# A change to a kernel

A Trainium2 kernel in raw Bass. Each change is traced through the code before it is run; then its result is given, and at the end why.

## The inputs

From the reference program:

~~~python
D_MODEL = 1024
BATCH = 1
SEQ = 256
DEPTH = 2
N_MIXERS = 2
N_META = 16
GDN_HEADS = 8
GDN_HEAD_DIM = 128
GDN_WIDTH = GDN_HEADS * GDN_HEAD_DIM
GDN_CONV = 4
CHUNK = 64
META_PAD = (-N_META) % CHUNK
SC_WIDTH = D_MODEL
SC_CONV = 3
D_FF = 2816
FFN_CONV = 3
N_LAYERS_A = (DEPTH + 1) // 2
N_LAYERS_B = DEPTH // 2
ALPHA = (2.0 * DEPTH) ** 0.25
BETA_INIT = (8.0 * DEPTH) ** -0.25
LN_EPS = 1e-5
RMS_EPS = 1e-6
L2_EPS = 1e-6
DEPTH_2 = 1
FOURIER_GROUPS = 4
FOURIER_WIDTH = D_MODEL // 2
FOURIER_GROUP_DIM = FOURIER_WIDTH // FOURIER_GROUPS
MLA_HEADS = 8
QK_NOPE_DIM = 64
QK_ROPE_DIM = 32
V_HEAD_DIM = (D_MODEL // 2) // MLA_HEADS
Q_LORA_RANK = 384
KV_LORA_RANK = 256
Q_BLOCK = 128
ROPE_THETA = 10000.0
NORM_EPS = 1e-6
N_ADA = 9
W_IN_COLS = FOURIER_WIDTH + Q_LORA_RANK + KV_LORA_RANK + QK_ROPE_DIM + 2 * D_MODEL
SPLIT_1 = FOURIER_WIDTH
SPLIT_2 = SPLIT_1 + Q_LORA_RANK
SPLIT_3 = SPLIT_2 + KV_LORA_RANK
SPLIT_4 = SPLIT_3 + QK_ROPE_DIM
_drawn_inputs = setup_inputs
def setup_inputs(seed=0):
    out = dict(first_inputs(seed))
    for name, value in second_inputs(seed + 1).items():
        if name != "x":
            out[name + "_2"] = value
    return out
def setup_inputs(seed=0):
    import zlib
    import numpy as np
    out = dict(_drawn_inputs(seed))
    spreads = {}
    factors = {'a_norm': 8.0,
     'ada_b_2': 4.644,
     'ffn1_norm_2': 8.0,
     'mix_norm_2': 8.0,
     'q_norm_2': 8.0,
     'w_q_up_2': 8.0,
     'kv_norm_2': 8.0,
     'w_kv_up_2': 4.573,
     'w_mla_out_2': 4.599,
     'ffn2_norm_2': 64.0,
     'final_norm_2': 8.847}
    for name, (base, spread) in spreads.items():
        noise = np.random.default_rng([zlib.crc32(name.encode()), seed]).standard_normal(out[name].shape)
        drawn = base * np.exp(spread * noise) if base else spread * noise
        out[name] = __import__('jax').numpy.asarray(drawn.astype(out[name].dtype))
    for name, factor in factors.items():
        out[name] = (out[name] * factor).astype(out[name].dtype)
    return out
~~~

## The kernel

This version passes the check below. Parts that the changes do not touch are left out, as marked.

~~~python
from contextlib import ExitStack
import numpy as np
import concourse.bass as bass
from concourse import mybir
F32 = mybir.dt.float32
F32R = mybir.dt.float32r
I32 = mybir.dt.int32
ALU = mybir.AluOpType
ACT = mybir.ActivationFunctionType
AX = mybir.AxisListType
P = 128
D = 1024
KT = D // P
SEQ = 256
META = 16
TOK = SEQ + META
D_FF = 2816
FT = D_FF // P
HEADS = 8
# ... lines 20 to 23 left out
LN_EPS, RMS_EPS, L2_EPS, NORM_EPS = 1e-5, 1e-6, 1e-6, 1e-6
# ... lines 25 to 28 left out
N_A = 262
N_F0 = 260
N_B = 258
N_F1 = 256
SLOTS = 4
# ... lines 34 to 38 left out
        self.name, self.first, self.units, self.blocks = name, first, units, blocks
def plan():
    first, out = 0, []
    for name, units, blocks in [
        ("a_in", 32, KT), ("a_out", 8, KT), ("up0", 2 * FT, KT), ("down0", 16, SLOT_BLOCKS),
        ("b_cx", 16, KT), ("b_gate", 8, KT), ("b_out", 8, KT), ("up1", 2 * FT, KT), ("down1", 16, SLOT_BLOCKS),
        ("up2", 2 * FT, KT), ("down2", 16, SLOT_BLOCKS), ("mix", 48, KT),
        ("up3", 2 * FT, KT), ("down3", 16, SLOT_BLOCKS),
    ]:
# ... lines 48 to 50 left out
PHASES = plan()
PH = {p.name: p for p in PHASES}
UNITS = PHASES[-1].first + PHASES[-1].units
BLOCKS_AFTER = {p.name: q.blocks for p, q in zip(PHASES, PHASES[1:])}
ADA_OPS = 9 * KT
ADA_AT = {"up0": 0, "down0": FT, "b_cx": FT + 16, "b_gate": FT + 24, "up1": FT + 28}
CONV_AT = {"up0": 0, "b_cx": FT, "up1": FT + KT}
GATE_AT = {"up0": 0, "up1": FT, "up2": 2 * FT, "up3": 3 * FT}
LATE_AT = {"up2": 0, "up3": FT}
# ... lines 60 to 66 stand in the diff
X_LAT, X_UF, X_GA, X_Q, X_K, X_V, X_GB, X_GC, X_FO, X_MO, X_OUT = 1, 6, 10, 14, 17, 19, 20, 28, 32, 36, 40
RHS_AT = {"x": 0, "gdn": 8, "ln0": 16, "ln1": 24, "ln2": 32, "rms0": 40, "rms1": 48, "rms2": 56}
C_IDENT, C_MEAN, C_ONES, C_CAUSAL, C_CAUSAL_META, C_SAME_META, C_LEVEL = range(7)
C_PAIR = C_LEVEL
N_CONST = C_LEVEL + LEVELS
_at = 0
def _place(n):
    global _at
    _at += n
    return _at - n
V_ACONV = _place(24 * 4)
V_FCONV = _place(2 * FT * 3)
V_BCONV = _place(KT * 3)
V_LN = _place(8 * KT)
V_ANORM = _place(1)
# ... lines 82 to 88 stand in the diff
V_KVN = _place(2)
V_INVF = _place(1)
V_SIGN = _place(1)
N_VEC = _at
def build(nc, io):
    ctx = ExitStack()
    with ctx:
        sem = lambda name: ctx.enter_context(nc.semaphore(name))
        base = (nc.sbuf_base + 63) // 32 * 32
        spot = [base]
        def at(name, shape, dt, offset):
            return nc.alloc_sbuf_tensor_at(name, shape, dt, offset=offset)
        def new(name, shape, dt=F32):
            size = int(np.prod(shape[1:])) * 4
            spot[0] += (size + 31) // 32 * 32
            return at(name, shape, dt, spot[0] - (size + 31) // 32 * 32)
# ... lines 105 to 107 left out
        hf = new("hf", [P, KT, TOK])
        xb_at = spot[0]
        xb = new("xb", [P, KT, TOK])
        hhi = new("hhi", [P, KT, TOK], F32R)
        hlo_at = spot[0]
        hlo = new("hlo", [P, KT, TOK], F32R)
        sqb = at("sqb", [P, KT, TOK], F32, hlo_at)
# ... lines 115 to 121 stand in the diff
        ab = new("ab", [P, 2, TOK])
        sb = new("sb", [P, 2, TOK])
        cm = new("cm", [P, N_CONST, P])
        vec = new("vec", [P, N_VEC])
        small = new("small", [P, 512])
# ... lines 127 to 129 left out
        spot[0] = arena
# ... lines 131 to 148 left out
        spot[0] = arena
# ... lines 150 to 166 left out
        spot[0] = arena + SEQ * 4
# ... lines 168 to 174 left out
        ps = [ctx.enter_context(nc.psum_tensor(f"ps{i}", [P, 512], F32)) for i in range(8)]
        raw_loaded = [sem(f"raw_loaded{s}") for s in range(SLOTS)]
        hi_split = sem("hi_split")
        lo_split = sem("lo_split")
# ... lines 179 to 184 stand in the diff
        f_tap, f_conv, f_gate, hid_hi, hid_ready = sem("f_tap"), sem("f_conv"), sem("f_gate"), sem("hid_hi"), sem("hid_ready")
        mean_mm, xc_ready, sq_ready, var_mm, y_ready, hf_ready = (sem(n) for n in ("mean_mm", "xc_ready", "sq_ready", "var_mm", "y_ready", "hf_ready"))
        sum_ready, guess_ready, eps_ready = sem("sum_ready"), sem("guess_ready"), sem("eps_ready")
# ... lines 188 to 194 stand in the diff
            return vec[:, i:i + 1] if isinstance(i, int) else vec[:, bass.ds(i, 1)]
        mm_ab, ab_ready, mm_gate, g_dve, g_act, gl_ready, mm_cum = (sem(n) for n in ("mm_ab", "ab_ready", "mm_gate", "g_dve", "g_act", "gl_ready", "mm_cum"))
        sq_gdn, mm_norm, cols_ready, d_diff, d_exp, m_ready = (sem(n) for n in ("sq_gdn", "mm_norm", "cols_ready", "d_diff", "d_exp", "m_ready"))
# ... lines 198 to 204 stand in the diff
        ld_dft, ang_ready, cs_ready, y_hi, y_lo = (sem(n) for n in ("ld_dft", "ang_ready", "cs_ready", "y_hi", "y_lo"))
        c_ready, b_tap = sem("c_ready"), sem("b_tap")
        ogb = at("ogb", [P, HEADS, N_A], F32, arena)
# ... lines 208 to 211 left out
        def eps_of(eps):
            c = 316 + (eps == RMS_EPS)
            return small[:, c:c + 1]
# ... lines 215 to 220 left out
        def a_of(i):
            return lambda m: small[:, 72 + KT * i + m:73 + KT * i + m]
        def sh_of(i):
            return lambda m: small[:, 3 * KT * i + m:3 * KT * i + m + 1]
# ... lines 225 to 229 left out
        def split_hi(act, t, s, blocks):
            if not blocks:
                return
            act.wait_ge(raw_loaded[s], t * 16 + 16)
            if not isinstance(t, int) or t:
                act.wait_ge(unit_done, t * SLOTS + (s + 1 - SLOTS))
            nc.scalar.activation(whi[:, s, 0:blocks * P], raw[:, s, 0:blocks * P], ACT.Copy).then_inc(hi_split, 1)
        def split_lo(dve, t, s, blocks):
            if not blocks:
                return
            dve.wait_ge(hi_split, t * SLOTS + (s + 1))
            nc.vector.tensor_tensor(wlo[:, s, 0:blocks * P], raw[:, s, 0:blocks * P],
                                    whi[:, s, 0:blocks * P], ALU.subtract).then_inc(lo_split, 1)
        def steps(eng, phase, body):
            t0, n = phase.first // SLOTS, phase.units // SLOTS
            after = BLOCKS_AFTER.get(phase.name, 0)
            whole = n if after == phase.blocks else n - 1
            with eng.Fori(0, whole) as i:
                body(i + t0, i, phase.blocks)
            if whole < n:
                body(n - 1 + t0, n - 1, after)
        def bcast(row, n):
            return row.unsqueeze(1).to_broadcast([P, n, row.shape[-1]])
        class Steps:
# ... lines 254 to 259 left out
            def after(self, n=None):
                self.eng.wait_ge(self.s, self.n if n is None else n)
        block = ctx.enter_context(nc.Block())
        @block.sync
        def _(sp):
# ... lines 265 to 274 left out
            for p in PHASES:
                t0, n = p.first // SLOTS, p.units // SLOTS
# ... lines 277 to 283 left out
            for m in range(KT):
                sp.wait_ge(y_ready, Y_AT[7] + m + 1)
                sp.dma_start(io["out"][:, m, :], outb[:, m, :]).then_inc(out_done, 16)
            sp.wait_ge(out_done, 16 * KT)
        @block.gpsimd
        def _(pool):
            for g, (b0, n) in enumerate(GROUPS):
                pool.wait_ge(mm_cb, g + 1)
# ... lines 292 to 305 stand in the diff
        def _(act):
            mine = Steps(act, act_step)
            def rhs_round(version, k, src, n):
# ... lines 309 to 409 left out
            def act_hidden(name, n, taps=None):
                def body(t, i, blocks):
                    for p in range(2):
# ... lines 413 to 415 left out
                        if taps is not None:
# ... lines 417 to 420 left out
                            nc.scalar.activation(sb[:, p, 0:n], tb[:, p, 0:n], ACT.Silu).then_inc(f_gate, 1)
                        else:
                            nc.scalar.activation(sb[:, p, 0:n], ps[s0][:, 0:n], ACT.Silu).then_inc(f_gate, 1)
# ... lines 424 to 426 left out
                        nc.scalar.activation(ahi[:, j, 0:n], ab[:, p, 0:n], ACT.Copy).then_inc(hid_hi, 1)
                steps(act, PH[name], body)
            def act_before_ln(i, name, n):
# ... lines 430 to 436 stand in the diff
                        act.wait_ge(sq_sum, i * (KT - 1) + max(2, m - 1))
                    nc.scalar.activation(ab[:, m % 2, 0:n], xb[:, m, 0:n], ACT.Square).then_inc(sq_ready, 1)
                done = 0
                for u in range(phase.units):
                    if u == phase.units - 1:
# ... lines 442 to 447 stand in the diff
                            done += 1
            def act_norm(i, n, eps, shift, version=None):
# ... lines 450 to 457 stand in the diff
                    for m in range(KT):
                        act.wait_ge(y_ready, Y_AT[i] + m + 1)
                        nc.scalar.activation(hhi[:, m, 0:n], xb[:, m, 0:n], ACT.Identity, bias=shift(m)).then_inc(rhs_hi, 1)
                if i < 4:
                    for m in range(KT):
                        act.wait_ge(y_ready, Y_AT[i] + m + 1)
                        nc.scalar.activation(hf[:, m, 0:n], xb[:, m, 0:n], ACT.Identity, bias=shift(m)).then_inc(hf_ready, 1)
            def act_ln(i, n, version=None):
                act_norm(i, n, LN_EPS, ln_shift(i), version)
            def act_late_norm(i, which, version, ready, squares, left):
                for m in range(KT):
# ... lines 469 to 471 left out
                    nc.scalar.activation(hhi[:, m, 0:SEQ], hf[:, m, 0:SEQ], ACT.Copy, scale=a_of(which)(m)).then_inc(rhs_hi, 1)
                for m in left:
                    nc.scalar.activation(squares[:, m, 0:SEQ], hf[:, m, 0:SEQ], ACT.Square).then_inc(sq_ready, 1)
# ... lines 475 to 480 stand in the diff
                        s0, s1 = 2 * p, 2 * p + 1
                        j = i * 2 + p
                        split_hi(act, t + 1, s0, blocks)
                        act.wait_ge(late_g, j + (LATE_AT[name] + 1))
                        nc.scalar.activation(sb[:, p, 0:SEQ], tb[:, p, 0:SEQ], ACT.Silu, bias=small[:, 302 + p:303 + p]).then_inc(f_gate, 1)
                        split_hi(act, t + 1, s1, blocks)
                        act.wait_ge(tiles_read, t * SLOTS + (SLOTS + s0 + 2))
                        nc.scalar.activation(ahi[:, j, 0:SEQ], ab[:, p, 0:SEQ], ACT.Copy).then_inc(hid_hi, 1)
                steps(act, PH[name], body)
# ... lines 490 to 503 stand in the diff
            act_before_ln(1, "down0", N_F0)
            act_ln(1, N_F0, "ln1")
            def b_cx(t, i, blocks):
                for p in range(2):
                    act.wait_ge(unit_done, t * SLOTS + (2 * p + 1))
                    act.wait_ge(tiles_read, t * SLOTS + (2 * p + SLOTS))
                    nc.scalar.activation(tb[:, p, 0:N_F0], ps[2 * p][:, 0:N_F0], ACT.Copy).then_inc(f_tap, 1)
# ... lines 511 to 590 left out
            for h in range(HEADS + 2):
                if h < HEADS:
# ... lines 593 to 595 left out
                    for c in range(2):
                        last = nc.scalar.activation(pr[:, h % 2, c, :], ps[4 + h % 2][:, c * SEQ:(c + 1) * SEQ], ACT.Exp,
                                                    scale=SM_SCALE, bias=small[:, 112 + 2 * h + c:113 + 2 * h + c],
                                                    accum_out=small[:, 128 + 2 * h + c:129 + 2 * h + c])
# ... lines 600 to 610 left out
                if h >= 2:
                    g = h - 2
                    half = slice((g % 2) * 64, (g % 2) * 64 + 64)
# ... lines 614 to 637 left out
        def _(dve):
            mine = Steps(dve, dve_step)
            def step(instruction):
                mine(instruction)
                mine.after()
# ... lines 643 to 821 left out
            for g in (4, 0, 1, 2, 3):
# ... lines 823 to 830 left out
                else:
                    for h in (2 * g, 2 * g + 1):
                        nc.vector.scalar_tensor_tensor(
                            ogb[:, h, 6:N_A].rearrange("p (c t) -> p c t", t=P), bn[:, 2 * h:2 * h + 2, :], col(V_ANORM),
                            zs[:, h, 6:N_A].rearrange("p (c t) -> p c t", t=P), ALU.mult, ALU.mult).then_inc(og_ready, 1)
            d_z(U_Z + 7)
            for h in range(HEADS):
# ... lines 838 to 846 stand in the diff
                t0, k, after, raw_tiles = phase.first // SLOTS, phase.units // SLOTS, BLOCKS_AFTER[name], RAW_TILES[name]
                shift, squares = tb[:, 0, 0:n], sb[:, 0, 0:n]
                x_of = lambda m: xb[:, m, 0:n]
                h_of = lambda m: hf[:, m, off:off + n]
# ... lines 851 to 857 stand in the diff
                        dve.wait_ge(sum_ready, SUMS_AT[norm] + m)
                    nc.vector.tensor_tensor(sums[:, 0:n], x_of(0) if m == 1 else sums[:, 0:n], x_of(m), ALU.add).then_inc(sum_ready, 2 if m == 1 else 1)
                def square_up(m):
                    dve.wait_ge(sq_ready, norm * KT + m + 1)
                    if m > 1:
                        dve.wait_ge(sq_sum, norm * (KT - 1) + m)
                    if m:
                        nc.vector.tensor_tensor(squares, ab[:, 0, 0:n] if m == 1 else squares, ab[:, m % 2, 0:n], ALU.add).then_inc(sq_sum, 2 if m == 1 else 1)
# ... lines 866 to 904 left out
            def dve_hidden(name, n, taps=None):
                def body(t, i, blocks):
                    for p in range(2):
# ... lines 908 to 919 left out
                        dve.wait_ge(unit_done, t * SLOTS + (s1 + 1))
# ... lines 921 to 925 left out
                        nc.vector.tensor_tensor(alo[:, j, 0:n], ab[:, p, 0:n], ahi[:, j, 0:n], ALU.subtract).then_inc(hid_ready, 1)
                        split_lo(dve, t + 1, s1, blocks)
                steps(dve, PH[name], body)
# ... lines 929 to 945 stand in the diff
                if i < 4:
                    step(nc.vector.tensor_tensor(v_, v_, t_, ALU.mult))
                else:
# ... lines 949 to 957 stand in the diff
                        dve.wait_ge(rhs_hi, RHS_AT[version] + m + 1)
                        nc.vector.scalar_tensor_tensor(hlo[:, m, 0:n], xb[:, m, 0:n], shift(m), hhi[:, m, 0:n],
                                                       ALU.add, ALU.subtract).then_inc(rhs_ready, 1)
                if meanwhile:
                    meanwhile()
            def dve_ln(i, n, version=None, meanwhile=None):
                dve_norm(i, n, xb, LN_EPS, ln_gain(i), ln_shift(i), version, meanwhile=meanwhile)
            for i in range(4):
                mine(nc.vector.tensor_scalar(vec[:, V_LN + 2 * i * KT:V_LN + (2 * i + 1) * KT], vec[:, V_LN + 2 * i * KT:V_LN + (2 * i + 1) * KT],
# ... lines 967 to 976 stand in the diff
            for j in range(2):
                dve_ada(ADA_AT["b_cx"] - 2 + j, j)
            def b_cx(t, i, blocks):
                for p in range(2):
# ... lines 981 to 983 left out
                    dve.wait_ge(unit_done, t * SLOTS + (2 * p + 2))
                    nc.vector.tensor_tensor(tb[:, p, 0:N_F0], tb[:, p, 0:N_F0], ps[2 * p + 1][:, 0:N_F0], ALU.mult).then_inc(f_conv, 1)
# ... lines 986 to 1009 left out
            rest_of_splits = dve_residual(2, "b_out", N_B, N_F0 - N_B)
            dve_ln(2, N_B, "ln2", meanwhile=rest_of_splits)
            dve_hidden("up1", N_F1, V_FCONV + FT * 3)
            rest_of_splits = dve_residual(3, "down1", N_F1, N_B - N_F1)
            dve_ln(3, N_F1, meanwhile=rest_of_splits)
            MIX = PH["mix"]
            M0 = MIX.first // SLOTS
            def mix_splits(u, k=1):
                for v in range(u, u + k):
# ... lines 1019 to 1026 stand in the diff
            mine(nc.vector.tensor_scalar(small[:, 72 + KT:72 + 2 * KT], small[:, 72 + KT:72 + 2 * KT], -0.5, None, ALU.mult))
            for g in (2, 8):
                last = nc.vector.tensor_scalar(small[:, g * KT:(g + 1) * KT], small[:, g * KT:(g + 1) * KT], 0.5, None, ALU.mult)
                if g == 2:
                    mine(last)
            last.then_inc(mods_ready, 1)
            dve.wait_ge(mods_ready, 1)
            def gated_residual(t, i, blocks, per, gate, squares=None):
                for s in range(0, SLOTS, per):
                    m = i * (SLOTS // per) + s // per
                    dve.wait_ge(unit_done, t * SLOTS + (s + per))
                    nc.vector.scalar_tensor_tensor(hf[:, m, 0:SEQ], ps[s][:, 0:SEQ], small[:, bass.ds(m + gate * KT, 1)],
                                                   hf[:, m, 0:SEQ], ALU.mult, ALU.add).then_inc(tiles_read, per)
                    for j in range(per):
                        split_lo(dve, t + 1, s + j, blocks)
                    if squares is not None and (squares != 6 or m < KT - 1):
                        add_squares(squares, m)
            def add_squares(norm, m):
                dve.wait_ge(sq_ready, m + (norm * KT + 1))
# ... lines 1046 to 1053 stand in the diff
                    if m == 0:
                        nc.vector.tensor_tensor(hlo[:, :, SEQ:N_SH], shifts(which), hhi[:, :, SEQ:N_SH], ALU.subtract)
                    nc.vector.scalar_tensor_tensor(hlo[:, m, 0:SEQ], hf[:, m, 0:SEQ], a_of(which)(m), hhi[:, m, 0:SEQ],
                                                   ALU.mult, ALU.subtract).then_inc(rhs_ready, 1)
# ... lines 1058 to 1060 left out
                v_, y_, t_ = tb[:, 0, 0:SEQ], ab[:, 0, 0:SEQ], sb[:, 0, 0:SEQ]
# ... lines 1062 to 1064 left out
            def dve_hidden_late(name):
                def body(t, i, blocks):
                    for p in range(2):
# ... lines 1068 to 1073 left out
                        dve.wait_ge(unit_done, t * SLOTS + (s1 + 1))
# ... lines 1075 to 1078 left out
                        nc.vector.scalar_tensor_tensor(ab[:, p, 0:SEQ], ab[:, p, 0:SEQ], small[:, 304 + p:305 + p], sb[:, p, 0:SEQ],
                                                       ALU.add, ALU.mult).then_inc(tiles_read, 2)
                        split_lo(dve, t + 1, s1, blocks)
                        dve.wait_ge(hid_hi, j + (HID_AT[name] + 1))
                        nc.vector.tensor_tensor(alo[:, j, 0:SEQ], ab[:, p, 0:SEQ], ahi[:, j, 0:SEQ], ALU.subtract).then_inc(hid_ready, 1)
# ... lines 1084 to 1091 stand in the diff
                last = nc.vector.tensor_scalar(wide(tb)[:, at_:at_ + SEQ], ps[4][:, at_:at_ + SEQ], 1.0 / ((f1 - f0) * P), NORM_EPS, ALU.mult, ALU.add)
            last.then_inc(lat_v, 1)
            mix_splits(X_UF + 2)
# ... lines 1095 to 1098 left out
            for j in range(5):
                at_ = 0 if j < 3 else SEQ
                nc.vector.tensor_tensor(lat[:, j, :], lat[:, j, :], wide(ab)[:, at_:at_ + SEQ], ALU.mult).then_inc(lat_y, 1)
# ... lines 1102 to 1139 left out
            for h in range(HEADS + 2):
# ... lines 1141 to 1161 left out
                if h >= 2:
                    g = h - 2
                    half = slice((g % 2) * 64, (g % 2) * 64 + 64)
# ... lines 1165 to 1187 left out
        def _(pe):
            def unit(t, s, blocks, n, rhi, rlo, out=None, first=True, last=True, k0=0, k_wait=None):
# ... lines 1190 to 1193 left out
                for k in range(blocks):
                    if k_wait is not None:
                        k_wait(k)
                    w = slice(k * P, (k + 1) * P)
                    nc.tensor.matmul(out, whi[:, s, w], rhi(k0 + k), start=first and k == 0, stop=False)
                    nc.tensor.matmul(out, whi[:, s, w], rlo(k0 + k), start=False, stop=False)
# ... lines 1200 to 1221 stand in the diff
            def stream(phase, n, version=None, norm=None):
                t0 = phase.first // SLOTS
                if version:
# ... lines 1225 to 1380 left out
            def down(name, n, norm=None):
                t0 = PH[name].first // SLOTS
                def wait_for(h0, upto):
                    def k_wait(k):
                        if h0 + k in upto:
                            pe.wait_ge(hid_ready, HID_AT[name.replace("down", "up")] + h0 + k + 1)
                    return k_wait
                def half(t, s):
                    h0 = SLOT_BLOCKS * (s % 2)
# ... lines 1390 to 1399 stand in the diff
                    if u == SLOTS:
                        shift_mm(norm, n)
                    if u == PH[name].units - 2:
# ... lines 1403 to 1417 stand in the diff
                nc.tensor.matmul(ps[4][:, 0:n], mean, sums[:, 0:n], start=True, stop=True).then_inc(mean_mm, 1)
            def sums_mm(i, n):
                pe.wait_ge(xc_ready, i * KT + 1)
                pe.wait_ge(sum_ready, SUMS_AT[i] + KT - 1)
                nc.tensor.matmul(ps[4][:, 0:n], mean, sums[:, 0:n], start=True, stop=False)
            def squares_mm(i, n):
                pe.wait_ge(sq_sum, (i + 1) * (KT - 1))
                nc.tensor.matmul(ps[5][:, 0:n], mean, sb[:, 0, 0:n], start=True, stop=False)
            def last_tile_mm(i, n):
                pe.wait_ge(xc_ready, i * KT + KT)
                nc.tensor.matmul(ps[4][:, 0:n], mean, xb[:, KT - 1, 0:n], start=False, stop=True).then_inc(mean_mm, 1)
                pe.wait_ge(sq_ready, i * KT + KT)
                nc.tensor.matmul(ps[5][:, 0:n], mean, ab[:, (KT - 1) % 2, 0:n], start=False, stop=True).then_inc(var_mm, 1)
            t0 = PH["a_out"].first // SLOTS
            first_step(t0, N_A, "gdn", until=SLOTS - 1)
            shift_mm(0, N_A)
            for u in range(SLOTS - 1, 2 * SLOTS):
                unit(t0 + u // SLOTS, u % SLOTS, KT, N_A, lambda k: hhi[:, k, 0:N_A], lambda k: hlo[:, k, 0:N_A],
                     k_wait=(lambda k: sums_mm(0, N_A) if k == KT - 1 else None) if u == 2 * SLOTS - 1 else None)
            squares_mm(0, N_A)
# ... lines 1438 to 1444 stand in the diff
            def b_out_k(u):
                def k_wait(k):
                    if u == 0:
# ... lines 1448 to 1451 left out
            for u in range(2 * SLOTS):
                unit(t0 + u // SLOTS, u % SLOTS, KT, N_B, lambda k: ahi[:, k, 0:N_B], lambda k: alo[:, k, 0:N_B], k_wait=b_out_k(u))
                if u == 2:
# ... lines 1455 to 1469 stand in the diff
                        pe.wait_ge(rhs_ready, RHS_AT[version] + k + 1)
                    elif k % 2 == 0:
                        pe.wait_ge(y_lo, k // 2 + 1)
# ... lines 1473 to 1502 left out
                mix_tile(u, "rms1")
# ... lines 1504 to 1510 left out
                mix_tile(u, "rms1")
# ... lines 1512 to 1556 left out
            for h in range(HEADS + 2):
# ... lines 1558 to 1579 left out
                if h >= 2:
                    g = h - 2
                    pe.wait_ge(t_read, g + 1)
                    half = (g % 2) * 64
                    for kc in range(2):
                        last = nc.tensor.matmul(ps[6 + g % 2][half:half + 64, 0:SEQ], vt[:, kc, g * 64:(g + 1) * 64], pt[:, g % 2, kc, :], start=kc == 0, stop=kc == 1)
                    last.then_inc(o_mm, 1)
            pe.wait_ge(o_ready, HEADS)
            for u in range(X_MO, X_OUT):
                mix_blocks(u, out_place(u, ohi, olo), lambda: pe.wait_ge(tiles_read, MIX.first + u + 1))
# ... lines 1590 to 1597 stand in the diff
    out = [i == j, np.full((P, P), 1.0 / D), np.ones((P, P)), i <= j, same & (i <= j), same]
    out.append(-1.0 * ((i >> 1 == j >> 1) & (i < j)))
    for l in range(1, LEVELS):
# ... lines 1601 to 1610 left out
def lay_out(a):
# ... lines 1612 to 1623 left out
    for l in range(2):
        u, g = np.split(a["ffn_w_up"][l], 2, axis=1)
        f[f"w_up{l}"] = pairs_of(u, g)
        f[f"w_down{l}"] = halves_of(a["ffn_w_down"][l])
# ... lines 1628 to 1634 stand in the diff
    vec[:, V_ACONV:V_ACONV + 96] = kqv.reshape(4, 24, P).transpose(2, 1, 0).reshape(P, 96)
    vec[:, V_FCONV:V_FCONV + 132] = a["ffn_conv"].reshape(2, 3, FT, P).transpose(3, 0, 2, 1).reshape(P, 132)
    vec[:, V_BCONV:V_BCONV + 24] = a["b_conv"][0].reshape(3, KT, P).transpose(2, 1, 0).reshape(P, 24)
    ln = np.stack([a["ln_mix_g"], a["ln_mix_b"], a["ln_ffn_g"], a["ln_ffn_b"]], 1)
    vec[:, V_LN:V_LN + 64] = ln.reshape(8 * KT, P).T
    vec[:, V_ANORM] = a["a_norm"][0]
    rows = np.arange(P) // META
    for at_, v_ in ((V_ALOG, a["a_log"][0]), (V_DT, a["a_dt_bias"][0])):
# ... lines 1643 to 1649 stand in the diff
    vec[:, V_QN:V_QN + 3] = a["q_norm_2"][0].reshape(3, P).T
    vec[:, V_KVN:V_KVN + 2] = a["kv_norm_2"][0].reshape(2, P).T
    f["vec"] = vec
# ... lines 1653 to 1655 left out
def mixing_layout(a, f):
    w = a["w_in_2"][0]
    u_f, q_lat, kv_lat, k_rope, gate = np.split(w, [512, 896, 1152, 1184], axis=1)
# ... lines 1659 to 1666 left out
    def units(blk):
# ... lines 1668 to 1686 left out
    f["vec"][64:96, V_INVF] = np.tile(inv.astype(np.float32), 2)
# ... lines 1688 to 1691 left out
def kernel(**inputs):
# ... lines 1693 to 1696 left out
    io = {n: nc.dram_tensor("in_" + n, v.shape, mybir.dt.from_np(v.dtype), kind="ExternalInput").ap() for n, v in arrays.items()}
    io["out"] = nc.dram_tensor("out", (P, KT, SEQ), F32, kind="ExternalOutput").ap()
# ... lines 1699 to 1702 left out
~~~

## The check

Each version is built for the chip and then run in the instruction-level simulator with its race detector on. The run must end, and the outputs must be finite and agree with the reference within bounds. A version can fail by a data race, a semaphore race, a deadlock, NaN or inf, wrong values, a read of memory that it has not written, or a refusal by the build. The simulator fills memory that was never written with NaN and refuses most reads of bytes that still belong to an earlier tile.

## Change 1, to the kernel above

~~~diff
--- before.py
+++ after.py
@@ -60,7 +60,10 @@
 Y_AT = {0: 0, 1: KT, 2: 2 * KT, 3: 3 * KT, 5: 4 * KT, 7: 5 * KT}
 N_SH = SEQ + 2
 HID_AT = {"up0": 0, "b_gate": FT, "up1": FT + KT, "up2": 2 * FT + KT, "up3": 3 * FT + KT}
-SUMS_AT = {i: (KT - 1) * min(i, 4) + KT * max(i - 4, 0) for i in range(8)}
+SUMS_AT = {0: 0, 1: 7, 2: 14, 3: 21, 4: 28, 5: 36, 6: 43, 7: 51}
+POOL_SUMS = ("a_out", "b_out")
+LN_AHEAD = 3
+ADA_BEFORE_LN = (0, 38, 52, 72)
 LN_PHASES = ("a_out", "down0", "b_out", "down1")
 RAW_TILES = {"a_out": 3, "down0": 2, "b_out": 3, "down1": 2}
 SHIFT_TILES = 2
@@ -82,7 +85,6 @@
 V_ALOG = _place(NBLK)
 V_DT = _place(NBLK)
 V_HEAD = _place(HEADS)
-V_C = _place(KT)
 V_ADAB = _place(9 * KT)
 V_NORM = _place(4 * KT)
 V_QN = _place(3)
@@ -115,7 +117,9 @@
         arena = spot[0]
         ahi = new("ahi", [P, FT, N_F0], F32R)
         alo = new("alo", [P, FT, N_F0], F32R)
-        acc = new("acc", [P, 9, D])
+        cb = new("cb", [P, D])
+        ada_end = spot[0] + 8 * D * 4
+        spot[0] = ada_end
         ring_at = spot[0]
         ring = new("ring", [P, 2, D])
         tb = new("tb", [P, 2, TOK])
@@ -179,6 +183,7 @@
         unit_done = sem("unit_done")
         tiles_read = sem("tiles_read")
         ld_x, ld_small, ld_cm, ld_ada = sem("ld_x"), sem("ld_small"), sem("ld_cm"), [sem("ld_ada0"), sem("ld_ada1")]
+        ld_c = sem("ld_c")
         ada_done = sem("ada_done")
         rhs_hi, rhs_ready = sem("rhs_hi"), sem("rhs_ready")
         a_tap, a_conv, a_act = sem("a_tap"), sem("a_conv"), sem("a_act")
@@ -188,7 +193,7 @@
         dve_step, act_step = sem("dve_step"), sem("act_step")
         out_done = sem("out_done")
         sums = sb[:, 1, :]
-        v_ready, sq_sum = sem("v_ready"), sem("sq_sum")
+        v_ready, sq_sum, rest_ready, rest_taken = sem("v_ready"), sem("sq_sum"), sem("rest_ready"), sem("rest_taken")
         ident = cm[:, C_IDENT, :]
         ones = cm[:, C_ONES, :]
         def v1(i):
@@ -198,7 +203,7 @@
         mm_gb, mm_cb, mm_tr, tr_read, mm_x, x_ready, mm_y, tu_ready, gu0_ready, mm_t0, qg_ready = (sem(n) for n in ("mm_gb", "mm_cb", "mm_tr", "tr_read", "mm_x", "x_ready", "mm_y", "tu_ready", "gu0_ready", "mm_t0", "qg_ready"))
         mm_v0, v0_read, vm_ready, mm_s0, mm_o0, s_ready = (sem(n) for n in ("mm_v0", "v0_read", "vm_ready", "mm_s0", "mm_o0", "s_ready"))
         mm_ks, r_ready, mm_vn, vn_ready, mm_ds, mm_o, o_read, og_ready = (sem(n) for n in ("mm_ks", "r_ready", "mm_vn", "vn_ready", "mm_ds", "mm_o", "o_read", "og_ready"))
-        mods_mm, mods_ready, ls_sq, lat_mm, lat_y, lat_hi, lat_ready = (sem(n) for n in ("mods_mm", "mods_ready", "ls_sq", "lat_mm", "lat_y", "lat_hi", "lat_ready"))
+        mods_ready, ls_sq, lat_mm, lat_y, lat_hi, lat_ready = (sem(n) for n in ("mods_ready", "ls_sq", "lat_mm", "lat_y", "lat_hi", "lat_ready"))
         four1, pf_ready, four2, f_hi, f_ready = (sem(n) for n in ("four1", "pf_ready", "four2", "f_hi", "f_ready"))
         q_mm, q_read, k_mm, k_read, v_mm, v_read = (sem(n) for n in ("q_mm", "q_read", "k_mm", "k_read", "v_mm", "v_read"))
         rope_ready, s_mm, m_ready2, p_exp, p_ready, t_mm, t_read, o_mm, o_hi, o_ready, gates_ready, lat_v, lat_guess, late_g, late_u = (sem(n) for n in ("rope_ready", "s_mm", "m_ready2", "p_exp", "p_ready", "t_mm", "t_read", "o_mm", "o_hi", "o_ready", "gates_ready", "lat_v", "lat_guess", "late_g", "late_u"))
@@ -292,14 +297,42 @@
                 pool.wait_ge(d_exp, 2 * g + 2)
                 q_ = blocks_at(1, b0, n)
                 nc.gpsimd.tensor_tensor(q_, q_, gt[:, b0:b0 + n, :].rearrange("p b t -> p (b t)"), ALU.mult).then_inc(qg_ready, 1)
-            pool.wait_ge(tiles_read, 4 + PH["up0"].first)
-            nc.gpsimd.memset(acc[:], 0.0).then_inc(ada_done, 1)
+            pool.wait_ge(rhs_ready, RHS_AT["gdn"] + HEADS)
+            pool.dma_start(cb[:], io["c"]).then_inc(ld_c, 16)
+            def ada_loads(o0, o1):
+                if o1 > o0:
+                    with pool.Fori(o0 // 2, o1 // 2) as i:
+                        for o in range(2):
+                            pool.wait_ge(ada_done, i * 2 + (o - 1))
+                            pool.dma_start(ring[:, o, :], io["ada_w"][i * 2 + o]).then_inc(ld_ada[o], 16)
+            def pool_sums(i, name, n):
+                first = PH[name].first
+                for m in range(1, KT - 1):
+                    if m < RAW_TILES[name]:
+                        pool.wait_ge(tiles_read, SLOTS + first + m + 1)
+                    else:
+                        pool.wait_ge(xc_ready, i * KT + m + 1)
+                    if m == SHIFT_TILES:
+                        pool.wait_ge(mean_mm, 2 * i + 1)
+                    if m > 1:
+                        pool.wait_ge(sum_ready, SUMS_AT[i] + m)
+                    nc.gpsimd.tensor_tensor(sums[:, 0:n], xb[:, 0, 0:n] if m == 1 else sums[:, 0:n], xb[:, m, 0:n],
+                                            ALU.add).then_inc(sum_ready, 2 if m == 1 else 1)
+            def pool_rest(i, n):
+                pool.wait_ge(rest_ready, i + 1)
+                for m in range(LN_AHEAD, KT):
+                    nc.gpsimd.tensor_tensor(xb[:, m, 0:n], xb[:, m, 0:n], tb[:, 1, 0:n], ALU.subtract).then_inc(rest_taken, 1)
+            pool_sums(0, "a_out", N_A)
+            pool_rest(0, N_A)
             for o in range(2):
                 pool.dma_start(ring[:, o, :], io["ada_w"][o]).then_inc(ld_ada[o], 16)
-            with pool.Fori(1, ADA_OPS // 2) as i:
-                for o in range(2):
-                    pool.wait_ge(ada_done, i * 2 + o)
-                    pool.dma_start(ring[:, o, :], io["ada_w"][i * 2 + o]).then_inc(ld_ada[o], 16)
+            ada_loads(2, ADA_BEFORE_LN[1])
+            pool_rest(1, N_F0)
+            ada_loads(ADA_BEFORE_LN[1], ADA_BEFORE_LN[2])
+            pool_sums(2, "b_out", N_B)
+            pool_rest(2, N_B)
+            ada_loads(ADA_BEFORE_LN[2], ADA_BEFORE_LN[3])
+            pool_rest(3, N_F1)
             pool.wait_ge(tiles_read, SLOTS + PH["mix"].first)
             pool.dma_start(dft[:], io["dft"]).then_inc(ld_dft, 16)
         @block.scalar
@@ -430,7 +463,8 @@
                 phase = PH[name]
                 per = 2 if phase.blocks == SLOT_BLOCKS else 1
                 t0, k, after = phase.first // SLOTS, phase.units // SLOTS, BLOCKS_AFTER[name]
-                mine(nc.scalar.activation(small[:, 314:315], eps_of(LN_EPS), ACT.Abs_reciprocal_sqrt))
+                if name != "a_out":
+                    mine(nc.scalar.activation(small[:, 314:315], eps_of(LN_EPS), ACT.Abs_reciprocal_sqrt))
                 def square(m):
                     act.wait_ge(xc_ready, i * KT + m + 1)
                     if m >= 2:
@@ -442,6 +476,11 @@
                         square(KT - 1)
                     split_hi(act, t0 + u // SLOTS + 1, u % SLOTS, phase.blocks if u // SLOTS < k - 1 else after)
                     tiles = (u + 1) // per
+                    if name == "a_out" and u == SLOTS:
+                        act.wait_ge(ld_c, 16)
+                        nc.scalar.activation(cb[:], cb[:], ACT.Silu).then_inc(c_ready, 1)
+                        act.wait_ge(eps_ready, 1)
+                        mine(nc.scalar.activation(small[:, 314:315], eps_of(LN_EPS), ACT.Abs_reciprocal_sqrt))
                     if u % per == per - 1 and tiles > RAW_TILES[name] and tiles < KT:
                         while done < tiles:
                             square(done)
@@ -450,8 +489,9 @@
                 if i < 4:
                     act.wait_ge(v_ready, i + 1)
                     nc.scalar.activation(ab[:, 0, 0:n], tb[:, 0, 0:n], ACT.Abs_reciprocal_sqrt).then_inc(guess_ready, 1)
+                    if i in (0, 2):
+                        mine(nc.scalar.activation(small[:, 314:315], eps_of(eps), ACT.Silu))
                 else:
-                    mine(nc.scalar.activation(small[:, 314:315], eps_of(eps), ACT.Abs_reciprocal_sqrt))
                     act.wait_ge(var_mm, i + 1)
                     nc.scalar.activation(ab[:, 0, 0:n], ps[5][:, 0:n], ACT.Abs_reciprocal_sqrt, bias=eps_of(eps)).then_inc(guess_ready, 1)
                 if version:
@@ -475,6 +515,7 @@
                 mine(nc.scalar.activation(small[:, 314:315], eps_of(RMS_EPS), ACT.Abs_reciprocal_sqrt))
                 act.wait_ge(var_mm, i + 1)
                 nc.scalar.activation(ab[:, 0, 0:SEQ], ps[5][:, 0:SEQ], ACT.Abs_reciprocal_sqrt, bias=eps_of(RMS_EPS)).then_inc(guess_ready, 1)
+                mine(nc.scalar.activation(small[:, 314:315], eps_of(RMS_EPS), ACT.Silu))
             def act_hidden_late(name):
                 def body(t, i, blocks):
                     for p in range(2):
@@ -490,14 +531,17 @@
             def act_down_squares(name, i):
                 def body(t, j, blocks):
                     for s in range(0, SLOTS, 2):
-                        for k in range(2):
-                            split_hi(act, t + 1, s + k, blocks)
+                        last = isinstance(j, int) and s == SLOTS - 2
+                        split_hi(act, t + 1, s, blocks)
+                        if not last:
+                            split_hi(act, t + 1, s + 1, blocks)
                         m = j * 2 + s // 2
                         act.wait_ge(tiles_read, t * SLOTS + (SLOTS + s + 2))
                         nc.scalar.activation(sqb[:, m, 0:SEQ], hf[:, m, 0:SEQ], ACT.Square).then_inc(sq_ready, 1)
+                        if last:
+                            split_hi(act, t + 1, s + 1, blocks)
+                mine(nc.scalar.activation(small[:, 314:315], eps_of(RMS_EPS), ACT.Abs_reciprocal_sqrt))
                 steps(act, PH[name], body)
-            act.wait_ge(eps_ready, 1)
-            nc.scalar.activation(small[:, 300:308], vec[:, V_C:V_C + KT], ACT.Silu).then_inc(c_ready, 1)
             act_before_ln(0, "a_out", N_A)
             act_ln(0, N_A, "ln0")
             act_hidden("up0", N_F0, V_FCONV)
@@ -838,9 +882,8 @@
                 rhs_rest("gdn", h, ogb[:, h, :], N_A)
             def dve_ada(o, r):
                 dve.wait_ge(ld_ada[r], (o // 2) * 16 + 16)
-                dve.wait_ge(ada_done, o + 1)
-                a_ = acc[:, o // KT, :] if isinstance(o, int) else acc[:, bass.ds(o // KT, 1), :].rearrange("p a n -> p (a n)")
-                nc.vector.scalar_tensor_tensor(a_, ring[:, r, :], small[:, bass.ds(o + 440, 1)], a_, ALU.mult, ALU.add).then_inc(ada_done, 1)
+                nc.vector.scalar_tensor_tensor(ring[:, r, :], ring[:, r, :], 1.0, cb[:], ALU.mult, ALU.mult,
+                                               accum_out=small[:, bass.ds(o + 440, 1)]).then_inc(ada_done, 1)
             def dve_residual(norm, name, n, off):
                 phase = PH[name]
                 per = 2 if phase.blocks == SLOT_BLOCKS else 1
@@ -851,7 +894,7 @@
                 def lo_of(u):
                     split_lo(dve, t0 + u // SLOTS + 1, u % SLOTS, phase.blocks if u // SLOTS < k - 1 else after)
                 def sum_up(m):
-                    if m == 0:
+                    if m == 0 or name in POOL_SUMS:
                         return
                     dve.wait_ge(tiles_read, SLOTS + phase.first + (m + 1) * per)
                     if m > 1:
@@ -929,17 +972,17 @@
             def dve_norm(i, n, src, eps, gain, shift, version=None, dst=None, meanwhile=None):
                 v_, y_, t_ = tb[:, 0, 0:n], ab[:, 0, 0:n], sb[:, 0, 0:n]
                 dst = xb if dst is None else dst
-                ahead = 3
                 def take_rest(m):
                     mine(nc.vector.tensor_tensor(xb[:, m, 0:n], xb[:, m, 0:n], tb[:, 1, 0:n], ALU.subtract))
                 if i < 4:
                     rest, rest2 = tb[:, 1, 0:n], sb[:, 1, 0:n]
                     dve.wait_ge(mean_mm, 2 * i + 2)
-                    step(nc.vector.scalar_tensor_tensor(rest, v_, -RAW_TILES[LN_PHASES[i]] / KT, ps[4][:, 0:n], ALU.mult, ALU.add))
+                    nc.vector.scalar_tensor_tensor(rest, v_, -RAW_TILES[LN_PHASES[i]] / KT, ps[4][:, 0:n], ALU.mult, ALU.add).then_inc(rest_ready, 1)
+                    dve.wait_ge(rest_ready, i + 1)
                     step(nc.vector.tensor_tensor(rest2, rest, rest, ALU.mult))
                     dve.wait_ge(var_mm, i + 1)
                     nc.vector.scalar_tensor_tensor(v_, ps[5][:, 0:n], eps, rest2, ALU.add, ALU.subtract).then_inc(v_ready, 1)
-                    for m in range(ahead):
+                    for m in range(LN_AHEAD):
                         take_rest(m)
                 dve.wait_ge(guess_ready, i + 1)
                 step(nc.vector.tensor_tensor(t_, y_, y_, ALU.mult))
@@ -949,9 +992,8 @@
                     step(nc.vector.scalar_tensor_tensor(v_, ps[5][:, 0:n], eps, t_, ALU.add, ALU.mult))
                 step(nc.vector.scalar_tensor_tensor(y_, v_, 3.0, y_, ALU.subtract, ALU.mult))
                 for m in range(KT):
-                    if i < 4 and m >= ahead:
-                        take_rest(m)
-                        mine.after()
+                    if i < 4 and m >= LN_AHEAD:
+                        dve.wait_ge(rest_taken, i * (KT - LN_AHEAD) + m - LN_AHEAD + 1)
                     nc.vector.scalar_tensor_tensor(dst[:, m, 0:n], src[:, m, 0:n], gain(m), y_, ALU.mult, ALU.mult).then_inc(y_ready, 1)
                 if version:
                     for m in range(KT):
@@ -967,10 +1009,9 @@
                                              -0.5, None, ALU.mult))
             mine(nc.vector.tensor_scalar(vec[:, V_NORM + 3 * KT:V_NORM + 4 * KT], vec[:, V_NORM + 3 * KT:V_NORM + 4 * KT], -0.5, None, ALU.mult))
             step(nc.vector.tensor_scalar(vec[:, V_QN:V_QN + 5], vec[:, V_QN:V_QN + 5], -0.5, None, ALU.mult))
-            dve.wait_ge(c_ready, 1)
-            step(nc.vector.tensor_copy(small[:, 440:512].rearrange("p (n k) -> p n k", k=KT), bcast(small[:, 300:308], 9)))
             rest_of_splits = dve_residual(0, "a_out", N_A, TOK - N_A)
             dve_ln(0, N_A, "ln0", meanwhile=rest_of_splits)
+            dve.wait_ge(c_ready, 1)
             dve_hidden("up0", N_F0, V_FCONV)
             rest_of_splits = dve_residual(1, "down0", N_F0, N_A - N_F0)
             dve_ln(1, N_F0, "ln1", meanwhile=rest_of_splits)
@@ -1019,8 +1060,8 @@
                     nxt = v + SLOTS
                     split_lo(dve, M0 + nxt // SLOTS, nxt % SLOTS, KT)
             step(nc.vector.memset(sums[:, 0:SEQ], 0.0))
-            dve.wait_ge(mods_mm, 3)
-            step(nc.vector.tensor_tensor(small[:, 0:72], ps[6][:, 0:72], vec[:, V_ADAB:V_ADAB + 72], ALU.add))
+            dve.wait_ge(ada_done, ADA_OPS)
+            step(nc.vector.tensor_tensor(small[:, 0:72], small[:, 440:512], vec[:, V_ADAB:V_ADAB + 72], ALU.add))
             for i in range(3):
                 step(nc.vector.scalar_tensor_tensor(small[:, 72 + KT * i:80 + KT * i], small[:, (3 * i + 1) * KT:(3 * i + 2) * KT], 1.0,
                                                     vec[:, V_NORM + KT * i:V_NORM + KT * (i + 1)], ALU.add, ALU.mult))
@@ -1046,8 +1087,24 @@
                 dve.wait_ge(sum_ready, m + (SUMS_AT[norm]))
                 nc.vector.tensor_tensor(sums[:, 0:SEQ], sums[:, 0:SEQ], {4: xb, 6: qt}.get(norm, sqb)[:, m, 0:SEQ], ALU.add).then_inc(sum_ready, 1)
             def down_squares(name, gate, norm):
+                phase = PH[name]
+                t0, k, after = phase.first // SLOTS, phase.units // SLOTS, BLOCKS_AFTER.get(name, 0)
                 step(nc.vector.memset(sums[:, 0:SEQ], 0.0))
-                steps(dve, PH[name], lambda t, i, blocks: gated_residual(t, i, blocks, 2, gate, norm))
+                with dve.Fori(0, k - 1) as i:
+                    gated_residual(i + t0, i, phase.blocks, 2, gate, norm)
+                t = t0 + k - 1
+                for s in range(0, SLOTS, 2):
+                    m = (k - 1) * 2 + s // 2
+                    if m == KT - 1:
+                        split_lo(dve, t + 1, s, after)
+                    dve.wait_ge(unit_done, t * SLOTS + (s + 2))
+                    nc.vector.scalar_tensor_tensor(hf[:, m, 0:SEQ], ps[s][:, 0:SEQ], small[:, m + gate * KT:m + gate * KT + 1],
+                                                   hf[:, m, 0:SEQ], ALU.mult, ALU.add).then_inc(tiles_read, 2)
+                    if m < KT - 1:
+                        split_lo(dve, t + 1, s, after)
+                        split_lo(dve, t + 1, s + 1, after)
+                        add_squares(norm, m)
+                return lambda: split_lo(dve, t + 1, SLOTS - 1, after)
             def dve_late_norm(i, which, version, left):
                 for m in range(KT):
                     dve.wait_ge(rhs_hi, RHS_AT[version] + m + 1)
@@ -1084,8 +1141,8 @@
                 steps(dve, PH[name], body)
             dve_late_norm(4, 0, "rms0", range(KT))
             dve_hidden_late("up2")
-            down_squares("down2", 2, 5)
-            dve_norm(5, SEQ, hf, NORM_EPS, a_of(1), sh_of(1), "rms1")
+            rest_of_splits = down_squares("down2", 2, 5)
+            dve_norm(5, SEQ, hf, NORM_EPS, a_of(1), sh_of(1), "rms1", meanwhile=rest_of_splits)
             mix_splits(0, X_UF + 2)
             dve.wait_ge(lat_mm, 1)
             for f0, f1, at_ in ((0, 3, 0), (3, 5, SEQ)):
@@ -1200,22 +1257,23 @@
                     ins = nc.tensor.matmul(out, wlo[:, s, w], rhi(k0 + k), start=False, stop=last and k == blocks - 1)
                 ins.then_inc(unit_done, 1)
             def first_step(t, n, version, norm=None, until=SLOTS):
-                for s in range(2):
+                ahead = 3 if version in ("ln0", "ln1", "ln2", "rms1") else 2
+                for s in range(ahead):
                     pe.wait_ge(lo_split, t * SLOTS + s + 1)
                     pe.wait_ge(tiles_read, t * SLOTS + s + 1)
-                    for k in range(KT):
-                        if s == 0:
-                            pe.wait_ge(rhs_hi, RHS_AT[version] + k + 1)
-                        w = slice(k * P, (k + 1) * P)
+                for k in range(KT):
+                    pe.wait_ge(rhs_hi, RHS_AT[version] + k + 1)
+                    w = slice(k * P, (k + 1) * P)
+                    for s in range(ahead):
                         nc.tensor.matmul(ps[s][:, 0:n], whi[:, s, w], hhi[:, k, 0:n], start=k == 0, stop=False)
                         nc.tensor.matmul(ps[s][:, 0:n], wlo[:, s, w], hhi[:, k, 0:n], start=False, stop=False)
-                for s in range(2):
+                for s in range(ahead):
                     for k in range(KT):
                         if s == 0:
                             pe.wait_ge(rhs_ready, RHS_AT[version] + k + 1)
                         ins = nc.tensor.matmul(ps[s][:, 0:n], whi[:, s, k * P:(k + 1) * P], hlo[:, k, 0:n], start=False, stop=k == KT - 1)
                     ins.then_inc(unit_done, 1)
-                for s in range(2, until):
+                for s in range(ahead, until):
                     if s == {4: 3, 6: 2}.get(norm):
                         pe_norm(norm, SEQ)
                     unit(t, s, KT, n, lambda k: hhi[:, k, 0:n], lambda k: hlo[:, k, 0:n])
@@ -1390,10 +1448,16 @@
                     unit(t, s, SLOT_BLOCKS, n, lambda k: ahi[:, k, 0:n], lambda k: alo[:, k, 0:n], out=ps[s - s % 2][:, 0:n],
                          first=s % 2 == 0, last=s % 2 == 1, k0=h0,
                          k_wait=wait_for(h0, range(FT)) if s < 2 else None)
-                if norm is None:
-                    with pe.Fori(t0, t0 + PH[name].units // SLOTS) as t:
+                if norm in (5, 7):
+                    t1 = t0 + PH[name].units // SLOTS - 1
+                    with pe.Fori(t0, t1) as t:
                         for s in range(SLOTS):
                             half(t, s)
+                    for s in range(SLOTS):
+                        if s == SLOTS - 1:
+                            seven_squares_mm(norm, n)
+                        half(t1, s)
+                    pe_norm(norm, n)
                     return
                 for u in range(PH[name].units):
                     half(t0 + u // SLOTS, u % SLOTS)
@@ -1403,15 +1467,16 @@
                         sums_mm(norm, n)
                         squares_mm(norm, n)
                 last_tile_mm(norm, n)
-            def mods(*vectors):
-                pe.wait_ge(ada_done, (vectors[-1] + 1) * KT + 1)
-                for i in vectors:
-                    for m in range(KT):
-                        last = nc.tensor.matmul(ps[6][:, KT * i + m:KT * i + m + 1], acc[:, i, m * P:(m + 1) * P], ones[:, 0:1], start=True, stop=True)
-                last.then_inc(mods_mm, 1)
             def pe_norm(i, n):
-                pe.wait_ge(sum_ready, SUMS_AT[i] + KT)
-                nc.tensor.matmul(ps[5][:, 0:n], cm[:, C_MEAN, :], sums[:, 0:n], start=True, stop=True).then_inc(var_mm, 1)
+                if i in (4, 6):
+                    pe.wait_ge(sum_ready, SUMS_AT[i] + KT)
+                    nc.tensor.matmul(ps[5][:, 0:n], cm[:, C_MEAN, :], sums[:, 0:n], start=True, stop=True).then_inc(var_mm, 1)
+                    return
+                pe.wait_ge(sq_ready, i * KT + KT)
+                nc.tensor.matmul(ps[5][:, 0:n], cm[:, C_MEAN, :], sqb[:, KT - 1, 0:n], start=False, stop=True).then_inc(var_mm, 1)
+            def seven_squares_mm(i, n):
+                pe.wait_ge(sum_ready, SUMS_AT[i] + KT - 1)
+                nc.tensor.matmul(ps[5][:, 0:n], cm[:, C_MEAN, :], sums[:, 0:n], start=True, stop=False)
             mean = cm[:, C_MEAN, :]
             def shift_mm(i, n):
                 pe.wait_ge(sum_ready, SUMS_AT[i] + SHIFT_TILES)
@@ -1438,7 +1503,6 @@
             last_tile_mm(0, N_A)
             stream(PH["up0"], N_A, "ln0")
             down("down0", N_F0, norm=1)
-            mods(0, 1, 2)
             stream(PH["b_cx"], N_F0, "ln1")
             stream(PH["b_gate"], N_F0)
             t0 = PH["b_out"].first // SLOTS
@@ -1455,15 +1519,12 @@
                     shift_mm(2, N_B)
             squares_mm(2, N_B)
             last_tile_mm(2, N_B)
-            mods(3, 4, 5)
             stream(PH["up1"], N_B, "ln2")
             down("down1", N_F1, norm=3)
-            mods(6, 7, 8)
             MIX = PH["mix"]
             M0 = MIX.first // SLOTS
             stream(PH["up2"], N_SH, "rms0", norm=4)
-            down("down2", SEQ)
-            pe_norm(5, SEQ)
+            down("down2", SEQ, norm=5)
             def mix_tile(u, version):
                 def k_wait(k):
                     if version:
@@ -1590,8 +1651,7 @@
             for u in range(X_OUT, MIX.units):
                 mix_tile(u, None)
             stream(PH["up3"], N_SH, "rms2", norm=6)
-            down("down3", SEQ)
-            pe_norm(7, SEQ)
+            down("down3", SEQ, norm=7)
 def constants():
     i, j = np.arange(P)[:, None], np.arange(P)[None, :]
     same = i // META == j // META
@@ -1628,7 +1688,8 @@
     for l, n in ((2, "ffn1"), (3, "ffn2")):
         f[f"w_up{l}"] = pairs_of(a[n + "_w_gate_2"][0], a[n + "_w_up_2"][0])
         f[f"w_down{l}"] = halves_of(a[n + "_w_down_2"][0])
-    f["ada_w"] = a["ada_w_2"][0].reshape(KT, P, 9, D).transpose(2, 0, 1, 3).reshape(ADA_OPS, P, D)
+    f["ada_w"] = a["ada_w_2"][0].T.reshape(ADA_OPS, P, D)
+    f["c"] = np.tile(a["c_2"].reshape(1, D), (P, 1))
     vec = np.zeros((P, N_VEC), np.float32)
     conv = a["a_conv"][0]
     kqv = np.concatenate([conv[:, 1024:2048], conv[:, 0:1024], conv[:, 2048:]], 1)
@@ -1643,7 +1704,6 @@
         vec[:, at_:at_ + MB] = np.repeat(v_, 2)[None]
         vec[:, at_ + MB] = v_[rows]
     vec[:, V_HEAD:V_HEAD + HEADS] = rows[:, None] == np.arange(HEADS)[None]
-    vec[:, V_C:V_C + KT] = a["c_2"].reshape(KT, P).T
     vec[:, V_ADAB:V_ADAB + 72] = a["ada_b_2"][0].reshape(72, P).T
     norms = np.stack([a["ffn1_norm_2"][0], a["mix_norm_2"][0], a["ffn2_norm_2"][0], a["final_norm_2"]])
     vec[:, V_NORM:V_NORM + 32] = norms.reshape(32, P).T
~~~

### Trace

1. Hunks in order.
 - `SUMS_AT` becomes a table; `POOL_SUMS`, `LN_AHEAD`, `ADA_BEFORE_LN` are new; `V_C` goes.
 - `acc` becomes `cb` plus a gap. New semaphores: `ld_c`, `rest_ready`, `rest_taken`. `mods_mm` goes.
 - Pool: loads `cb`, sums a_out/b_out tiles into `sums` (`sb[:,1]`), subtracts `tb[:,1]` from `xb[3..7]`, streams `ring` in parts.
 - ACT: Silu of `cb` at unit 4 of a_out, table preloads to `small[:,314]`, a late split in `act_down_squares`.
 - DVE: `dve_ada` accumulates into `small[:,440+o]`; `sum_up` is skipped for `POOL_SUMS`; `dve_norm` waits `rest_taken`; mods come from `small`; `down_squares` is unrolled at its end.
 - PE: `first_step` takes 3 units ahead; `down` finishes norms 5 and 7 in `ps[5]`; `mods` goes.
 - Host: `ada_w` transposed, `c` tiled.

2. `SUMS_AT`. Norms 0 to 3 give 7 increments each (2+1·5): 0, 7, 14, 21, 28. Norm 4 gives 8: 36. Norm 5 now gives 7, since `add_squares` runs for m<7: 43. Norm 6 gives 8: 51. The table agrees.

3. `cb` space. `ada_end = spot[0] + 8 * D * 4` after a 4096 B `cb` gives 9·4096 B, so `ring_at` does not move. `f["c"]` is [128, 1024], as is `cb`. Its load waits `rhs_ready` ≥ 8+8 = 16, the end of the gdn tiles. Whether every arena overlay is dead by then depends partly on lines left out; the last gdn results derive from `ogb`, so nothing printed contradicts it. ACT waits `ld_c` 16, and DVE waits `c_ready` 1 before up0. Ordered.

4. Does `ring` get overwritten too early? Op p=2i+o waits `ada_done` ≥ p−1, so op p−2 has finished. p=2: 1. p=37: 36. p=51: 50. p=71: 70. The consumers start at 0, 22, 38, 46, 50, with ops 36 and 37 after `dve_ln(1)`. Loads up to 37 need only 36 ops, so Pool reaches `pool_rest(1)` without those two. Loads up to 51 need 50, which b_gate supplies. No cycle.

5. Values of the mods. `ada_w.T.reshape(72, P, D)` makes row p of op o the weights of output 128o+p; multiplied by silu(c) and summed over the free dimension, this gives column 440+o. `V_ADAB` uses the same layout. `dve.wait_ge(ada_done, ADA_OPS)` is 72, now without the memset's 1. Correct.

6. PE `first_step` with `ahead = 3`: three open groups lie in `ps[0]`, `ps[1]`, `ps[2]`, different banks, so one start flag clears no other group. `until=SLOTS - 1` occurs with "gdn", where ahead is 2. The `split_lo` for s=2 waits on ACT only; no wait back on this step is printed. Closed.

7. `down` for 5 and 7: `seven_squares_mm` waits 36+7=43 and starts `ps[5]`; `half` writes `ps[2]`; `pe_norm` then waits `sq_ready` 48 and stops `ps[5]` with `sqb[7]`. Seven sums plus one tile is the full sum. For norm 7, 51+7=58 and 64. Consistent.

8. `pool_rest`: does anything order its writes after the other readers of `xb[3..7]`? DVE waits `mean_mm` 2i+2, writes `rest` with `.then_inc(rest_ready, 1)`, and only afterwards waits `var_mm`. Pool waits `rest_ready` i+1 alone, then writes `xb[m]` for m = 3..7.
 The PE queue is `squares_mm` (`sq_sum` ≥ 7(i+1), hence squares 0..6 consumed), then in `last_tile_mm` a wait on `xc_ready` 8i+8, the matmul on `xb[7]` that increments `mean_mm`, and only then the wait on `sq_ready` 8i+8. So `mean_mm` 2i+2 covers PE's read of `xb[7]` and ACT's reads of `xb[0..6]`.

9. ACT's read of `xb[7]` remains: `square(KT-1)` waits `xc_ready` 8i+8 and then `sq_sum` 7i+6, and reads `xb[:, 7]` into `ab[:, 1]`, incrementing `sq_ready` to 8i+8. For i=0, Pool's m=7 write follows `xc_ready` 8 → `mean_mm` 2 → `rest_ready` 1; ACT's read follows `xc_ready` 8 by another branch.
 Could DVE learn of square 7 before `rest_ready`? `square_up` reaches only m=6, since `sq_sum` ends at 7 per norm. The `split_hi` after square 7 belongs to the last unit, whose `split_lo` appears to be the returned `rest_of_splits`, run after the norm. The old code subtracted every tile after the `var_mm` wait, which carried `sq_ready` 8; moving the subtraction to Pool leaves that wait behind. Four Pool instructions on tiles 3 to 6 run first, which is time and not an order. The pair is unordered in all four layer norms.

10. `pool_sums`, m=2 for a_out: `RAW_TILES` is 3, so it waits `tiles_read` for tile 2, then `mean_mm` 1, then reads raw `xb[2]`. The correction `-RAW_TILES/KT` of the shift in `rest` shows that the three raw tiles are later centred in place. DVE does that once the shift exists, also after `mean_mm` 1. Formerly `sum_up(2)` read `xb[2]` on DVE's own queue; the early `return` now drops that read and its waits. Whether the omitted lines hold another wait on `sum_ready` before centring tile 2 is not visible. If not, Pool's read and DVE's write of `xb[2]` are a second unordered pair, and a centred tile would also be summed wrongly.

11. `rest` itself: Pool reads `tb[:,1]`; DVE passes `rest_taken` 5(i+1) before its last `y_ready`, and ACT's later users of `tb` follow `y_ready`. Tiles m ≥ 3 are scaled after `rest_taken` 5i+m−2: 1..5 for i=0. Closed. The Trainium skill's overview says that engines run in parallel and synchronize only through semaphores, so Pool and ACT have no other order in step 9.

12. Forecast: step 9 is a read and a write of `xb[7]` with no semaphore chain between them, met first in layer norm 0, and step 10 probably adds another at a_out. No deadlock or count error appeared. The race detector should report a data race. The doubt is whether it flags accesses that in simulated time lie some operations apart, and what the omitted lines of `dve_residual` wait for.

Verdict before the run: it fails with a data race (chance of passing: 24 in 100).

### Result

The version failed with a data race.

~~~text
RaceCondition: Single-core race (core 0)
WRITE(xb_53) without proper synchronization with prior op READ(xb_53) which is Activation instruction #224, but this WRITE is only synchronized with Activation instructions through #223.
Prior Instruction I-1514 : ACT Activation wait:S[sq_sum]>=6 out=[dt.float32@ab_62_set+272:[[544, 128], [1, 262]]] in=[dt.float32@xb_53_set+1904:[[2176, 128], [1, 262]], 0, 1, 0] func=ActivationFunctionType.Square  update:S[sq_ready]++1
Current Instruction I-867 :  PL TensorTensor out=[dt.float32@xb_53_set+1904:[[2176, 128], [1, 262]]] in=[dt.float32@xb_53_set+1904:[[2176, 128], [1, 262]], dt.float32@tb_61_set+272:[[544, 128], [1, 262]]] op=AluOpType.subtract  update:S[rest_taken]++1
~~~

## Trying a fix

Step 9 found this fault: ACT instruction #224, the Square that waits for `sq_sum` 6, reads `xb[:, 7]` (offset 1904), and Pool's subtraction I-867 writes it, synchronized only through #223. `pool_rest` needs a wait for `sq_ready`, for every norm.

~~~diff
--- before.py
+++ after.py
@@ -322,4 +322,6 @@
                 pool.wait_ge(rest_ready, i + 1)
                 for m in range(LN_AHEAD, KT):
+                    if m == KT - 1:
+                        pool.wait_ge(sq_ready, i * KT + KT)
                     nc.gpsimd.tensor_tensor(xb[:, m, 0:n], xb[:, m, 0:n], tb[:, 1, 0:n], ALU.subtract).then_inc(rest_taken, 1)
             pool_sums(0, "a_out", N_A)
~~~

The eighth square of norm i brings `sq_ready` to 8i+8, so the write of tile 7 follows ACT's read in all four norms. That square needs only `xc_ready` and `sq_sum`, both earlier than `rest_ready`, so no cycle arises. Later squares follow `rest_taken`, so the count stays ordered. Step 10's pair was not reported before this message, likely because an omitted wait orders it. The risk is a later fault in the ring, `cb` or `down_squares`. Chance of passing: 80 in 100.

The patched version failed with a data race.

~~~text
RaceCondition: Single-core race (core 0)
WRITE(small_66) without proper synchronization with prior op WRITE(small_66) which is Activation instruction #632, but this WRITE is only synchronized with Activation instructions through #631.
Prior Instruction I-2234 : ACT Activation out=[dt.float32@small_66_set+314:[[512, 128], [1, 1]]] in=[dt.float32@small_66_set+317:[[512, 128], [1, 1]], 0, 1, 0] func=ActivationFunctionType.Abs_reciprocal_sqrt  update:S[act_step]++1
Current Instruction I-2237 : ACT Activation out=[dt.float32@small_66_set+314:[[512, 128], [1, 1]]] in=[dt.float32@small_66_set+317:[[512, 128], [1, 1]], 0, 1, 0] func=ActivationFunctionType.Silu  update:S[act_step]++1
~~~

### A second try, on top of the first

The first race is gone, and a second one that it hid now shows. Prior I-2234 (#632) is the `Abs_reciprocal_sqrt` preload into `small[:, 314:315]` (offset 314, input 317, hence `RMS_EPS`) in `act_late_norm`. Current I-2237 is the Silu preload which the change added below it, likely in norm 4. Between them ACT waits only for `var_mm` and issues the guess. Neither gives ACT a wait on #632: synchronization reaches #631. Engine order alone does not count for these two ACT writes. A repair can supply a wait for ACT's own completion before the Silu. The guess follows #632 on the same engine and raises `guess_ready` to i+1, the count `dve_norm` uses too, so that wait covers both, in norms 4 and 6. In `act_norm` the two preloads are separated by `v_ready`, which follows ACT's later squares.

~~~diff
--- before.py
+++ after.py
@@ -518,4 +518,5 @@
                 act.wait_ge(var_mm, i + 1)
                 nc.scalar.activation(ab[:, 0, 0:SEQ], ps[5][:, 0:SEQ], ACT.Abs_reciprocal_sqrt, bias=eps_of(RMS_EPS)).then_inc(guess_ready, 1)
+                act.wait_ge(guess_ready, i + 1)
                 mine(nc.scalar.activation(small[:, 314:315], eps_of(RMS_EPS), ACT.Silu))
             def act_hidden_late(name):
~~~

`guess_ready` rises once per norm, so its wait for i+1 ends only when the guess, and with it the earlier preload, has completed. The increment is already issued on ACT, so no deadlock can follow, and the next one comes after the wait. The preload in `act_down_squares` follows hidden tiles whose waits cover later ACT splits. Among what remains untested are the end of `down_squares`, the mix phase and norm 7. Chance of passing: 77 in 100.

The patched version passed the check.

The pass confirms both waits: `sq_ready` before Pool's write of tile 7, and `guess_ready` before the Silu preload in `act_late_norm`. It does not test either wait without the other in a passing version, and the patched version was not run on a chip. The first wait cures the race on tile 7, where a wrong order would change a value that the kernel uses. The second wait only meets the check's rule: it orders two writes to `small[:, 314:315]`, a column whose value no printed line reads, so the results in the printed code do not depend on it. In return the Silu preload in norms 4 and 6 waits for the guess, and Pool's last subtraction waits for ACT's last square.

## Why change 1 failed

The deciding rule is in the Trainium skill's overview: engines synchronize only through semaphores. Before the change, DVE's `take_rest` for every m followed its `var_mm` wait, which carried all eight squares. After it, Pool waits only for `rest_ready`, which carries `mean_mm` and so the first seven squares. A chip has the same hazard on tile 7, since the four earlier Pool subtractions give only time. No run on a chip is shown.

The second fault has its own rule in the check, borne out by the second message: before one engine other than TensorE writes a byte a second time, it needs an explicit drain or a wait that covers the completion of the first write, or of a later compute instruction of that engine. Before the change, `act_late_norm` wrote `small[:, 314:315]` only once, with the `Abs_reciprocal_sqrt` preload, so no second write came right behind it.

The trace in hindsight. The forecast of a data race was right, and steps 8 and 9 decided it with the reported pair. The trace missed the second race, between two ACT preloads: step 1 lists the preloads to `small[:,314]`, but no later step asks what orders one after the other.

Step 12's "step 10 probably adds another at a_out" is false as a finding of the check: the patched version keeps `pool_sums` unchanged and passes. Step 10 itself was conditional and rested on left-out lines.

Step 9's "all four layer norms" follows from the code, but the first message shows only norm 0, and the patch added the wait for all four at once. Steps 3 and 6, and step 9's remark on `rest_of_splits`, also leaned on unprinted lines.

The result settles the first half of step 12's doubt: the detector flags the pair by its missing synchronization, although four Pool subtractions come before the write. What the omitted lines of `dve_residual` wait for is still not printed.

To carry over. When an in-place write moves to another engine and starts from an earlier signal, list every reader of each tile that the old, later wait covered. Here the last tile's square was covered through `var_mm`. When a change adds a second write to a scratch column, check also for a wait between the two writes, even on one engine.
